# A change to a kernel

A Trainium2 kernel in Tile. Each change is traced through the code before it is run; then its result is given, and at the end why.

## The inputs

From the reference program:

~~~python
D_MODEL = 1024
BATCH = 1
SEQ = 128
DEPTH = 2
DEC_BATCH = 1
DEC_SEQ = 512
PAST_LEN = 128
GRID_W = 64
GROUP_W = D_MODEL // 4
HEAD_DIM = 64
DA_HEADS = GROUP_W // HEAD_DIM
DA_QK = HEAD_DIM // 2
DA_V = HEAD_DIM
MLA_HEADS = GROUP_W // HEAD_DIM
MLA_NOPE = HEAD_DIM
MLA_ROPE = HEAD_DIM // 2
MLA_V = HEAD_DIM
MLA_Q_LORA = GROUP_W
MLA_KV_LORA = GROUP_W // 2
NA_HEADS = GROUP_W // HEAD_DIM
NA_DIM = HEAD_DIM
NA_KR = 8
NA_KC = 16
CONV_CH = GROUP_W
CONV_W = 31
D_FF = 4 * D_MODEL
ROPE_BASE = 10000.0
QBLK = 128
EPS = 1e-6
N_MOD = 6
IN_SIZES = (2 * DA_HEADS * DA_QK, 2 * DA_HEADS * DA_QK, DA_HEADS * DA_V,
            MLA_Q_LORA, MLA_KV_LORA, MLA_ROPE,
            NA_HEADS * NA_DIM, NA_HEADS * NA_DIM, NA_HEADS * NA_DIM,
            2 * CONV_CH)
IN_COLS = sum(IN_SIZES)
IN_OFFSETS = tuple(int(o) for o in np.cumsum(IN_SIZES)[:-1])
MIX_OUT = DA_HEADS * DA_V + MLA_HEADS * MLA_V + NA_HEADS * NA_DIM + CONV_CH
~~~

The reference program's inputs, by name, type and shape:

~~~text
x_prompt: float32 [1, 128, 1024]
x_sample: float32 [1, 512, 1024]
c: float32 [1, 1024]
cache_da_k: float32 [1, 2, 4, 128, 64]
cache_da_v: float32 [1, 2, 4, 128, 64]
cache_mla_ckv: float32 [1, 2, 128, 128]
cache_mla_krope: float32 [1, 2, 128, 32]
cache_na_k: float32 [1, 2, 4, 128, 64]
cache_na_v: float32 [1, 2, 4, 128, 64]
c_ctx: float32 [1024]
w_mod: float32 [2, 1024, 6144]
b_mod: float32 [2, 6144]
g_norm_mix: float32 [2, 1024]
g_norm_ff: float32 [2, 1024]
w_in: float32 [2, 1024, 2464]
da_lambda_q1: float32 [2, 32]
da_lambda_k1: float32 [2, 32]
da_lambda_q2: float32 [2, 32]
da_lambda_k2: float32 [2, 32]
g_da_subln: float32 [2, 64]
g_mla_q: float32 [2, 256]
w_mla_qup: float32 [2, 256, 384]
g_mla_kv: float32 [2, 128]
w_mla_kvup: float32 [2, 128, 512]
na_rpb: float32 [2, 4, 15, 31]
conv_dw: float32 [2, 31, 256]
conv_b: float32 [2, 256]
conv_ln_g: float32 [2, 256]
conv_ln_b: float32 [2, 256]
w_out: float32 [2, 1024, 1024]
w_ff1: float32 [2, 1024, 4096]
w_ff2: float32 [2, 4096, 1024]
g_final: float32 [1024]
~~~

## The kernel

This version passes the check below. Parts that the changes do not touch are left out, as marked.

~~~python
import contextlib
import math
import numpy as np
import concourse.bass as bass
import concourse.tile as tile
from concourse import mybir
F32 = mybir.dt.float32
F32R = mybir.dt.float32r
AF = mybir.ActivationFunctionType
ALU = mybir.AluOpType
AX = mybir.AxisListType
L = 2
T = 640
# ... lines 14 to 23 left out
C_BMOD, C_GMIX, C_GFF, C_DW, C_DB = 0, 48, 56, 64, 126
C_LNG, C_LNB, C_GQ, C_GKV, C_GSUB, NCOL = 128, 130, 132, 134, 135, 136
SH1, SC1, G1, SH2, SC2, G2 = range(6)
# ... lines 27 to 33 left out
F_AT, F_SIZE = _addresses([
    ("x", 20480), ("rope", 4096), ("ident", 512), ("ones", 512), ("bones", 512), ("cols", 2 * NCOL * 4),
    ("gfin", 32), ("mods", 768), ("gs", 128), ("dwh", 248), ("lnh", 16), ("gda", 8),
    ("lam", 64), ("eps", 4), ("sm", 256), ("sq", 80),
    ("c", 8192), ("e", 12800), ("edge", 2048), ("raw", 12288), ("conv", 10960),
    ("mla", 11264), ("tmp", 6144),
# ... lines 40 to 44 left out
A_AT, A_SIZE = _addresses([("va", 6144), ("vb", 6144), ("pt", 5120), ("edge", 2048), ("cr", 512)])
B_AT, B_SIZE = _addresses([("na", 11264), ("da", 11264)])
RATE = (2700,1000,700,900,440)
MODT = 34
# ... lines 49 to 51 left out
PL = (0, 15, 22, 24, 27, 26, 34, 34, 41, 46, 59, 25, 28, 58, 63, 18, 23)
# ... lines 53 to 58 left out
BGP = (100,100,100,100,100)
# ... lines 60 to 65 left out
KINDS = ("D", "D")
# ... lines 67 to 69 left out
class Builder:
    def __init__(self, tc, sb, ps, d):
# ... lines 72 to 79 left out
        self.bg, self.credit = [], 0
# ... lines 81 to 87 left out
        self.mods = self.F("mods", 0, 2, 2, 48)
        self.gs = self.F("gs", 0, 2, 2, 8)
        self.cb = self.F("c", 0, 2, 1024)
        self.norm_at("mla", 6144)
        self.hh = self.R("h", 0, 8, T)
        self.hl = self.R("h", 20480, 8, T)
        self.chains, self.clock = [], 0
        self.banks = [g[:, 0:512] for g in self.gb] + [s[:, a:a + 512] for a in (0, 512) for s in self.sb]
        self.ring = self.banks
        self.junk = None
# ... lines 98 to 111 left out
    def F(self, name, off, *shape):
        return self._view(self.fa, F_AT[name] + off, shape)
    def R(self, name, off, *shape):
        if name in O_AT:
            return self._view(self.ot, O_AT[name] + off, shape)
        return self._view(self.ra, R_AT[name] + off, shape)
    def norm_at(self, name, off):
        self.acc, self.rn = self.F(name, off, T), self.F(name, off + 2560, T)
    def g(self):
        self.gi += 1
        return self.ring[self.gi % len(self.ring)]
# ... lines 123 to 136 left out
    def A(self, name, off, *shape):
        return self._view(self.at, A_AT[name] + off, shape)
# ... lines 139 to 143 left out
    def col(self, l, c, n=1):
        return self.F("cols", (l * NCOL + c) * 4, n)
    def mod(self, l, v, which):
        return self.mods[:, l, v, which * 8:which * 8 + 8]
# ... lines 148 to 150 left out
    def table(self, name):
        load = self.nc.scalar.preload_act_table_set(name)
        for b in self.users:
            self.after(load, b)
        self.users = [load]
# ... lines 156 to 158 left out
    def split(self, hi, lo, src, lo_eng=None):
        nc = self.nc
        nc.scalar.copy(hi, src)
        (lo_eng or nc.gpsimd).tensor_tensor(out=lo, in0=src, in1=hi.bitcast(F32), op=ALU.subtract)
    def w_raw(self, n):
        return self.F("raw", 4096 * (n % 3), 1024) if n != 3 else self.R("oa", 0, 1024)
# ... lines 165 to 169 left out
    def w_hl(self, n):
        i = self.w_slot(n)
        if i < 2:
            return self.R("w", 4096 * i, 1024), self.R("w", 8192 + 4096 * i, 1024)
# ... lines 174 to 179 left out
    def w_cut(self):
        while self.w_split < min(self.w_load, self.ng):
            n = self.w_split
            i = self.w_slot(n)
            if self.held[i] or (i > 1 and self.we is None):
# ... lines 185 to 188 left out
            for j, s in enumerate((slice(0, 512), slice(512, 1024))):
# ... lines 190 to 209 left out
    def fill(self, ns):
        self.credit = min(self.credit + ns, 2500)
        while self.bg and self.credit >= self.bg[0][0]:
            self.credit -= self.bg[0][0]
            self.next_bg()
    @contextlib.contextmanager
    def later(self, by):
        p = self.tc.cur_priority
        self.tc.cur_priority = p + by
        yield
        self.tc.cur_priority = p
    def next_bg(self):
        _, step, by = self.bg.pop(0)
        with self.later(by), (self.tc.issue_after(self.mark.ins) if self.mark and PACE else contextlib.nullcontext()):
            step()
    def chain(self, gen, name=None):
        self.chains.append([gen, 0, name])
    def tick(self, ns=0):
        self.clock += ns
        for ch in list(self.chains):
            if ch[1] <= self.clock:
                wait = next(ch[0], END)
                if wait is END:
# ... lines 233 to 236 left out
    def finish_chains(self, name=None):
        for ch in list(self.chains):
            if name in (None, ch[2]):
                for _ in ch[0]:
                    pass
                self.chains.remove(ch)
    def drain(self, left=0):
        while len(self.bg) > left:
            self.next_bg()
    def mod_load(self, l, j, slot):
        self.nc.sync.dma_start(slot, self.d["wmod"][l, j])
    def mod_dot(self, l, j, slot, v):
        self.nc.vector.tensor_tensor_reduce(
            out=self.junk, in0=slot, in1=self.cb[:, v], scale=1.0, scalar=0.0,
            op0=ALU.mult, op1=ALU.add, accum_out=self.mods[:, l, v, j:j + 1])
    def mod_bias(self, l, which):
        nc = self.nc
        for v in range(2):
            nc.vector.tensor_tensor(out=self.mod(l, v, which), in0=self.mod(l, v, which),
                                    in1=self.col(l, C_BMOD + which * 8, 8), op=ALU.add)
    def mod_gain(self, l, site):
        nc = self.nc
        which, g = (SC1, C_GMIX) if site == 0 else (SC2, C_GFF)
        for v in range(2):
            nc.vector.scalar_tensor_tensor(out=self.gs[:, site, v], in0=self.mod(l, v, which), scalar=1.0,
                                           in1=self.col(l, g, 8), op0=ALU.add, op1=ALU.mult)
    def sumsq(self, m, h, eng):
        nc = self.nc
        t0, t1 = HALF[h]
        sq = self.tmp(t1 - t0) if m else self.acc[:, t0:t1]
        nc.scalar.activation(sq, self.x[:, m, t0:t1], AF.Square)
        self.sum_add()
        if m:
            self.squares = (eng, self.acc[:, t0:t1], sq)
    def sum_add(self):
        if self.squares:
            eng, acc, sq = self.squares
            eng.tensor_tensor(out=acc, in0=acc, in1=sq, op=ALU.add)
# ... lines 275 to 298 left out
    def norm(self, l, site, h):
# ... lines 300 to 302 left out
        yield
        sh = SH1 if site == 0 else SH2
        prev = None
        def low(k, t):
            for v, a, b in self.spans(h):
                nc.vector.scalar_tensor_tensor(out=self.hl[:, k, a:b], in0=t[:, a - t0:b - t0],
                                               scalar=self.mod(l, v, sh)[:, k:k + 1],
                                               in1=self.hh[:, k, a:b].bitcast(F32), op0=ALU.add, op1=ALU.subtract)
        for k in range(8):
# ... lines 312 to 320 left out
            if k < 7:
                yield
        low(*prev)
    def resid(self, l, which, m, h, ps):
        nc = self.nc
        t0, _ = HALF[h]
        for v, a, b in self.spans(h):
            xs = self.x[:, m, a:b]
            self.mark = nc.vector.scalar_tensor_tensor(out=xs, in0=ps[:, a - t0:b - t0], scalar=self.mod(l, v, which)[:, m:m + 1],
                                           in1=xs, op0=ALU.mult, op1=ALU.add)
    def conv_g(self, c):
        return self.F("conv", 2800 * c, 700)
    def conv_y(self, c):
        return self.F("conv", 5600 + 2680 * c, 670)
# ... lines 335 to 339 left out
    def conv_cols(self, l):
        nc = self.nc
        nc.vector.tensor_scalar(out=self.F("dwh", 0, 62), in0=self.col(l, C_DW, 62), scalar1=0.5, scalar2=None, op0=ALU.mult)
        nc.vector.tensor_scalar(out=self.F("lnh", 0, 4), in0=self.col(l, C_LNG, 4), scalar1=0.5, scalar2=None, op0=ALU.mult)
    def conv_taps(self, l, c):
# ... lines 345 to 347 left out
        def first():
            nc.vector.tensor_scalar(out=y, in0=g[:, 0:670], scalar1=dwh[:, c, 0:1],
                                    scalar2=self.col(l, C_DB + c), op0=ALU.mult, op1=ALU.add)
        def tap(j):
            nc.vector.scalar_tensor_tensor(out=y, in0=g[:, j:j + 670], scalar=dwh[:, c, j:j + 1],
                                           in1=y, op0=ALU.mult, op1=ALU.add)
        self.bg.append((450, first, BGP[l]))
        for j in range(1, 31):
            self.bg.append((780, lambda j=j: tap(j), BGP[l]))
        if c == 1:
            self.bg.append((0, lambda: self.chain(self.conv_finish(l, (self.R("oa", 0, 2, T), self.R("oa", 5120, 2, T)))), 0))
    def conv_finish(self, l, dst):
# ... lines 360 to 362 left out
        z = [self.F("conv", 2560 * c, T) for c in range(2)]
        lnh = self.F("lnh", 0, 2, 2)
        ys = self.F("conv", 0, 670)
        nc.gpsimd.tensor_tensor(out=ys, in0=y[0], in1=y[1], op=ALU.add)
        for _ in range(CY):
            yield
        ps = [self.g(), self.g()]
        for b, (u0, u1, _) in enumerate(seq):
            nc.tensor.matmul(ps[b][:, 0:u1 - u0], self.ones, ys[:, u0:u1], start=True, stop=True)
        for c in range(2):
            for b, (u0, u1, _) in enumerate(seq):
                nc.vector.scalar_tensor_tensor(out=y[c][:, u0:u1], in0=ps[b][:, 0:u1 - u0], scalar=-1.0 / 256,
                                               in1=y[c][:, u0:u1], op0=ALU.mult, op1=ALU.add)
        yield
# ... lines 377 to 379 left out
        nc.gpsimd.tensor_tensor(out=z[0], in0=z[0], in1=z[1], op=ALU.add)
        for _ in range(CZ):
            yield
        r = [self.F("e", 6144, 512), self.A("cr", 0, 128)]
        ps = [self.g(), self.g()]
        for b, (u0, u1, t0) in enumerate(seq):
            nc.tensor.matmul(ps[b][:, 0:u1 - u0], self.ones, z[0][:, t0:t0 + u1 - u0], start=True, stop=True)
        for b, (u0, u1, t0) in enumerate(seq):
            self.rsq(r[b], ps[b][:, 0:u1 - u0], 1.0 / 256)
        yield
        for c in range(2):
            for b, (u0, u1, t0) in enumerate(seq):
                nc.vector.tensor_tensor(out=z[c][:, t0:t0 + u1 - u0], in0=y[c][:, u0:u1], in1=r[b], op=ALU.mult)
            nc.vector.tensor_scalar(out=z[c], in0=z[c], scalar1=lnh[:, 0, c:c + 1], scalar2=lnh[:, 1, c:c + 1],
                                    op0=ALU.mult, op1=ALU.add)
            yield
# ... lines 396 to 400 left out
        yield
        for c in range(2):
            nc.vector.scalar_tensor_tensor(out=z[c], in0=th[c], scalar=1.0, in1=z[c], op0=ALU.add, op1=ALU.mult)
        yield
        for c in range(2):
# ... lines 406 to 409 left out
            yield
    def rope(self, dst, src, t0, n, rows=slice(0, 128)):
        nc = self.nc
        sh = self.tmp(n)[rows]
        nc.vector.stream_shuffle(sh, src, SHUF)
        nc.vector.tensor_tensor(out=dst, in0=src, in1=self.cosT[rows, t0:t0 + n], op=ALU.mult)
        nc.gpsimd.tensor_tensor(out=sh, in0=sh, in1=self.sinT[rows, t0:t0 + n], op=ALU.mult)
        nc.gpsimd.tensor_tensor(out=dst, in0=dst, in1=sh, op=ALU.add)
# ... lines 418 to 420 left out
    def pieces(self, evac):
        wv = self.w_get(128)
        for h, (t0, t1) in enumerate(HALF):
# ... lines 424 to 428 left out
            yield
    def conv_evac(self, l, c, part):
        nc = self.nc
        def evac(h, ps):
            t0, t1 = HALF[h]
            if part == "b":
                self.tabled(nc.scalar.activation(self.F("conv", 5600 + 2680 * c, T)[:, t0:t1], ps[:, 0:t1 - t0], AF.Tanh, scale=0.5))
                return
            th = self.F("conv", 5600 + 2680 * c, T)
# ... lines 438 to 440 left out
            nc.vector.scalar_tensor_tensor(out=out, in0=th[:, t0:t0 + nl].rearrange("p (w r) -> p w r", r=8), scalar=1.0,
                                           in1=ps[:, 0:nl].rearrange("p (w r) -> p w r", r=8), op0=ALU.add, op1=ALU.mult)
            if t1 > NLAT:
                nc.vector.scalar_tensor_tensor(out=g[:, 557:685], in0=th[:, 512:640], scalar=1.0,
                                               in1=ps[:, nl:t1 - t0], op0=ALU.add, op1=ALU.mult)
                self.conv_taps(l, c)
        return evac
    def in_conv(self, l, chain):
# ... lines 449 to 453 left out
        for k in range(8):
            next(chain, None)
# ... lines 456 to 464 left out
    def v(self, name):
        return self.A("va" if name == "na" else "vb", 0, 6, 256)
    def in_v(self, l, name):
# ... lines 468 to 473 left out
        kr = self.F("mla", 0, 256)
        if da:
            nc.gpsimd.memset(kr, 0.0)
        for k0, k1 in ((0, 3), (3, 6), (6, 8)) if da else ((0, 4), (4, 8)):
            wv = self.w_get(n)
            for j in range(5):
# ... lines 480 to 483 left out
                if k1 == 8:
                    if da:
                        nc.scalar.copy(kr[:, 64 + 32 * j:96 + 32 * j], acc[j][:, 256:288])
                    nc.scalar.copy(v[:, 5 if j == 4 else j], acc[j][:, 0:256])
# ... lines 488 to 492 left out
    def in_kr(self, l, src):
# ... lines 494 to 499 left out
        nc.scalar.copy(kr[64:96, 640:768], ps[64:96, NLAT:T])
        nc.sync.dma_start(self.d["mkr"][l], kr[64:96, 640:768])
        for t in (0, 256):
            self.rope(kr[64:96, t:t + 256], ps[64:96, t:t + 256], t, 256, rows=slice(64, 96))
# ... lines 504 to 507 left out
    def na_evac(self, l, p, kind):
        nc = self.nc
        def evac(h, ps):
# ... lines 511 to 516 left out
            nc.scalar.copy(k[:, t0:t0 + nl], ps[:, 0:nl])
            if t1 > NLAT:
                nc.scalar.copy(k[:, 640:768], ps[:, nl:t1 - t0])
                nc.sync.dma_start(self.d["nak"][l, :, p], k[:, 640:768])
        return evac
    def da_evac(self, l, p, kind):
        nc = self.nc
        def evac(h, ps):
# ... lines 525 to 527 left out
            if t1 > NLAT:
                c0 = 512 if kind == "q" else 640
                nc.scalar.copy(dst[:, c0:c0 + 128], ps[:, nl:t1 - t0])
# ... lines 531 to 534 left out
    def mla_raw(self):
        return self.F("mla", 0, 2, T), self.F("mla", 5120, KEYS), self.F("mla", 8192, KEYS)
    def lora_norm(self, srcs, gains, scale):
# ... lines 538 to 540 left out
        for s in srcs:
            sq = self.tmp(n)
            nc.scalar.activation(sq, s, AF.Square)
            sqs.append(sq)
        if len(sqs) > 1:
            nc.gpsimd.tensor_tensor(out=sqs[0], in0=sqs[0], in1=sqs[1], op=ALU.add)
        for _ in range(3):
            yield
# ... lines 549 to 554 left out
    def in_mla(self, l):
# ... lines 556 to 558 left out
        def ev_q(i):
            def evac(h, ps):
                t0, t1 = HALF[h]
                nc.scalar.copy(qd[:, i, t0:t1], ps[:, 0:t1 - t0])
            return evac
        def ev_kv(h, ps):
            t0, t1 = HALF[h]
            nl = min(t1, NLAT) - t0
            nc.scalar.copy(ckv[:, t0:t0 + nl], ps[:, 0:nl])
            if t1 > NLAT:
                nc.scalar.copy(ckv[:, 640:768], ps[:, nl:t1 - t0])
        def lora():
            for t0, t1 in HALF:
                yield from self.lora_norm([qd[:, 0, t0:t1], qd[:, 1, t0:t1]],
                                          [self.col(l, C_GQ), self.col(l, C_GQ + 1)], 1.0 / 256)
                yield
            for t0, t1 in ((0, 256), (256, 512), (640, 768)):
                yield from self.lora_norm([ckv[:, t0:t1]], [self.col(l, C_GKV)], 1.0 / 128)
                yield
            nc.sync.dma_start(self.d["mckv"][l], ckv[:, 640:768])
            self.split(*self.mla_cn(), ckv)
        yield from self.pieces(ev_q(0))
        yield from self.pieces(ev_q(1))
        yield from self.pieces(ev_kv)
        self.da_cut(0)
        self.chain(self.da_stacks(0))
        self.chain(lora())
# ... lines 586 to 588 left out
    def turn_out(self, u):
        self.pti += 1
        n = u["nb"] * 128
        u["pt"] = self.A("pt", 2560 * (self.pti % 2), n)
        self.nc.scalar.copy(u["pt"], u["t"][:, 0:n])
    def pv(self, u, p, vals):
        u["o"] = self.g()[:, 0:128]
        for b, v in enumerate(vals):
            self.nc.tensor.matmul(u["o"], v[:, p * 128:p * 128 + 128] if v.shape[1] > 128 else v, u["pt"][:, b * 128:b * 128 + 128],
                                  start=b == 0, stop=b == len(vals) - 1)
    def o_copy(self, u, h, i, row):
        r = slice(64 * (h % 2), 64 * (h % 2) + 64)
        self.nc.scalar.copy(row[r, i * 128:i * 128 + 128], u["o"][r])
    def o_split(self, u, h, i):
        r, c = slice(64 * (h % 2), 64 * (h % 2) + 64), slice(i * 128, i * 128 + 128)
        hi, lo = (self.R("ob", off, 2, T)[r, h // 2, c] for off in (0, 5120))
# ... lines 605 to 613 left out
    def edge(self, p):
        return self.F("edge", 0, 4, 128) if p else self.A("edge", 0, 4, 128)
# ... lines 616 to 627 left out
    def na_unit(self, l, h, i, orow):
        nc = self.nc
        p, r0 = h // 2, 64 * (h % 2)
        rows = slice(r0, r0 + 64)
        q = self.qk_q("na", p)[rows, i * 128:i * 128 + 128]
        k = self.qk_k("na", p)[rows]
# ... lines 634 to 649 left out
        def mx():
# ... lines 651 to 653 left out
            else:
                kind = (0, 1, 1, 2)[i]
                nc.vector.tensor_tensor_reduce(out=u["s_"], in0=u["s_"], in1=self.na_bias(kind), scale=-1.0,
                                               scalar=3e38, op0=ALU.add, op1=ALU.min, accum_out=m)
# ... lines 658 to 697 left out
    def stk(self, mm):
        return self.R("h", 5632 * mm, T), self.R("h", 5632 * mm + 2560, KEYS)
    def da_hl(self):
        return [self.R("h", 22528 + o, n) for o, n in ((0, T), (2560, T), (5120, KEYS), (8192, KEYS))]
# ... lines 702 to 708 left out
    def da_stacks(self, p):
        for par in range(2):
            yield from self.da_stack(p, par)
    def da_stack(self, p, par):
        nc = self.nc
        qh, ql, kh, kl = (a.bitcast(F32) for a in self.da_hl())
        for mm in (2 * par, 2 * par + 1):
            rows = slice(32 * mm, 32 * mm + 32)
            sq, sk = (a.bitcast(F32) for a in self.stk(mm))
            for b in range(4):
                to = slice(32 * b, 32 * b + 32)
                nc.sync.dma_start(sq[to], (qh, qh, ql, ql)[b][rows])
                nc.sync.dma_start(sk[to], (kh, kl, kh, kl)[b][rows])
                if b % 2:
                    yield
    def da_unit(self, l, h, i, orow):
# ... lines 725 to 728 left out
        sq = self.F("sq", 40 * (h // 2 % 2), 5, 2)
# ... lines 730 to 747 left out
        def sc():
# ... lines 749 to 755 left out
            nc.vector.scalar_tensor_tensor(out=e1, in0=e2, scalar=r, in1=e1, op0=ALU.mult, op1=ALU.add)
            nc.gpsimd.tensor_scalar(out=sq[:, i, h % 2:h % 2 + 1], in0=s[:, 0:1], scalar1=s[:, 0:1], scalar2=64.0 * EPS,
# ... lines 758 to 765 left out
    def pipeline(self, l, hooks):
# ... lines 767 to 770 left out
        rows = [self.F("conv", 5120 + 2560 * p, T) for p in range(2)]
# ... lines 772 to 774 left out
        for t in range(n + depth):
            if t < n:
                make, h, i = order[t]
                units.append(make(l, h, i, rows[h // 2]))
            for p in PROGRAM:
                if p == "|":
                    yield t
# ... lines 782 to 788 left out
                if stage == "oc" and make == self.da_unit and h % 2 == 1 and i == 4:
                    self.chain(self.da_finish(l, h // 2, rows[h // 2]), "da")
            if t in hooks:
                hooks[t]()
    def da_finish(self, l, p, row):
        nc = self.nc
        o = (self.R("oa", 0, 2, T), self.R("oa", 5120, 2, T))
        sq = self.F("conv", 0, T)
        nc.scalar.activation(sq, row, AF.Square)
        eb = self.F("conv", 2560, T)
        src = self.F("sq", 40 * p, 10)
        nc.gpsimd.tensor_copy(eb.rearrange("p (a b) -> p a b", b=64), src.unsqueeze(2).to_broadcast([128, 10, 64]))
        for _ in range(5):
            yield
        for t0, t1 in ((0, 512), (512, 640)):
            ps = self.g()
            nc.tensor.matmul(ps[:, 0:t1 - t0], self.bones, sq[:, t0:t1], start=True, stop=False)
            for t in range(t0, t1, 128):
                nc.tensor.matmul(ps[:, t - t0:t - t0 + 128], eb[:, t:t + 128], self.ident, start=False, stop=t + 128 == t1)
            r = sq[:, t0:t1]
            self.tabled(nc.scalar.activation(r, ps[:, 0:t1 - t0], AF.Ln, scale=1.0 / 64))
            nc.scalar.activation(r, r, AF.Exp, scale=-0.5)
        yield
        nc.vector.scalar_tensor_tensor(out=row, in0=row, scalar=self.F("gda", 4 * l, 1), in1=sq,
                                       op0=ALU.mult, op1=ALU.mult)
        yield
        self.split(o[0][:, p], o[1][:, p], row)
    def out_pieces(self, l, regs, ngran, mt, last=False):
        kt = 2 * len(regs)
        mv = [(self.R(r, 0, 2, T), self.R(r, 5120, 2, T)) for r in regs]
# ... lines 819 to 827 left out
        def after(m, h, ps):
            self.resid(l, G1, m, h, ps)
            if last:
                self.sumsq(m, h, self.nc.gpsimd if h or m < PM else self.nc.vector)
        if last:
            ws = [self.w_get(width) for _ in range(ngran)]
            for h in range(2):
                for gi, wv in enumerate(ws):
                    for mm in range(mt):
# ... lines 837 to 842 left out
                        yield
# ... lines 844 to 846 left out
        for gi in range(ngran):
            wv = self.w_get(width)
            for mm in range(mt):
                for h in range(2):
# ... lines 851 to 855 left out
                    yield
    def mla_cn(self):
        return self.R("h", 33792, KEYS), self.R("h", 36864, KEYS)
    def kv_up(self, l):
# ... lines 860 to 866 left out
        for p in range(2):
            for c0 in (0, 384):
                ps = self.g()
                wc = slice(p * 128, p * 128 + 128)
                self.mm3(ps[:, 0:384], (w[0][:, wc], w[1][:, wc]), (cn[0][:, c0:c0 + 384], cn[1][:, c0:c0 + 384]), True, True)
                nc.scalar.copy(self.mk[0:64, 2 * p, c0:c0 + 384], ps[0:64, 0:384])
                nc.vector.tensor_copy(self.mk[0:64, 2 * p + 1, c0:c0 + 384], ps[64:128, 0:384])
                yield
        v = self.v("na")
        for j in range(6):
# ... lines 877 to 881 left out
            nc.scalar.copy(v[:, j], ps)
            yield
    def q_up(self, l):
        nc = self.nc
        qd = self.mla_raw()[0]
        qn = (self.R("ob", 0, 2, T), self.R("ob", 5120, 2, T))
# ... lines 888 to 890 left out
        for _ in range(4):
            yield
        wv = self.w_get(384)
        rot = self.tmp(T)
        for m in (2, 0, 1):
            for h, (t0, t1) in enumerate(HALF):
# ... lines 897 to 906 left out
                yield
# ... lines 908 to 911 left out
    def ff_lead(self, l):
        self.norm_at("conv", 0)
        for self.out_n in range(1, 9):
            next(self.out)
            yield
    def hid(self, c, m):
        if c % 2:
            return self.R("oa", 2560 * m, T), self.R("ob", 2560 * m, T)
# ... lines 920 to 943 left out
    def outer(self, ws, ps, h, k):
        t0, t1 = HALF[h]
        for i, wv in enumerate(ws):
# ... lines 947 to 957 left out
    def ff1_start(self, l):
# ... lines 959 to 962 left out
        for pair in range(2):
            ws += [self.w_get(128) for _ in range(2)]
            ps = self.banks[6:]
            if pair == 0:
                self.ring = self.banks[:6]
# ... lines 968 to 980 left out
        self.ring = self.banks
# ... lines 982 to 988 left out
            self.mm3(ps[:, 0:t1 - t0], (wv[0][:, k, cols], wv[1][:, k, cols]), (hi[:, t0:t1], lo[:, t0:t1]), k == 0, k == 3)
        return ps
    def ff2(self, l, c, q):
        wv = self.w_get(256)
        for h in range(2):
            for mm in range(2):
                m = 2 * q + mm
                ps = self.ff2_piece(l, c, wv, m, mm, h)
                if h == 1 and mm == 1:
                    self.w_done()
                self.resid(l, G2, m, h, ps)
            self.tick(1200)
    def ff2_end(self, l, c, chain):
        ws = [self.w_get(256) for _ in range(4)]
        for h in range(2):
            for q in range(4):
                for mm in range(2):
                    m = 2 * q + mm
                    ps = self.ff2_piece(l, c, ws[q], m, mm, h)
                    if h == 1 and mm == 1:
                        self.w_done()
                    self.resid(l, G2, m, h, ps)
                    self.sumsq(m, h, self.nc.vector)
                    if h == 1:
                        for _ in range((LEADM, LEADF)[l].count(m)):
                            next(chain)
        if l + 1 < L:
            self.sum_add()
    def lam(self, l):
        nc = self.nc
        lv = self.A("cr", 0, 2, 2, 32)
        nc.sync.dma_start(self.A("cr", 0, 128), self.d["lamv"][l].partition_broadcast(128))
        pr = self.tmp(64).rearrange("p (a b) -> p a b", b=32)
        nc.gpsimd.tensor_tensor(out=pr, in0=lv[:, :, 0], in1=lv[:, :, 1], op=ALU.mult)
        sm = self.small(2)
        nc.vector.tensor_reduce(out=sm, in_=pr, axis=AX.X, op=ALU.add)
        nc.scalar.activation(sm, sm, AF.Exp)
        init = 0.8 - 0.6 * math.exp(-0.3 * l)
        lam = self.F("lam", 4 * l, 1)
        nc.vector.tensor_tensor(out=lam, in0=sm[:, 1:2], in1=sm[:, 0:1], op=ALU.subtract)
        nc.vector.tensor_scalar(out=lam, in0=lam, scalar1=-init, scalar2=None, op0=ALU.add)
        nc.vector.tensor_scalar(out=self.F("gda", 4 * l, 1), in0=self.col(l, C_GSUB), scalar1=1.0 - init, scalar2=None,
                                op0=ALU.mult)
    def start(self):
        nc, d = self.nc, self.d
        self.table(TABLE_TANH)
        ct = self.F("sq", 0, 8, 2)
        nc.sync.dma_start(ct, d["ct"])
        nc.scalar.dma_start(self.F("ident", 0, 256), d["cst"][:, 1024:1280])
        for l in range(L):
            nc.gpsimd.dma_start(self.F("cols", l * NCOL * 4, NCOL), d["cols"][l])
# ... lines 1040 to 1046 stand in the diff
        for k in range(8):
            if k == XPOS:
                for i in range(2):
                    self.mod_load(0, js[i], ring[i])
            nc.sync.dma_start(self.x[:, k], d["xT"][:, k])
        if XPOS == 8:
            for i in range(2):
                self.mod_load(0, js[i], ring[i])
        for _ in range(4):
            self.w_dma()
        nc.vector.memset(self.eps, EPS)
        nc.vector.tensor_reduce(out=sel, in_=self.ident.rearrange("p (g r) -> p r g", r=32)[:, 0:2], axis=AX.X, op=ALU.add)
        gain = self.gs[:, 1, 0]
        nc.vector.scalar_tensor_tensor(out=gain, in0=self.col(0, C_BMOD + SC1 * 8, 8), scalar=1.0, in1=self.col(0, C_GMIX, 8),
                                       op0=ALU.add, op1=ALU.mult)
        th = self.small(4 * 4).rearrange("p (a b) -> p a b", b=2)
        self.tabled(nc.scalar.activation(th, ct, AF.Tanh, scale=0.5))
        self.table(TABLE_LN)
        nc.vector.tensor_scalar(out=th, in0=th, scalar1=0.5, scalar2=0.5, op0=ALU.mult, op1=ALU.add)
        nc.vector.tensor_tensor(out=ct, in0=ct, in1=th, op=ALU.mult)
        for v in range(2):
            for k in range(8):
                nc.tensor.transpose(self.sb[1 + v][:, k * 128:k * 128 + 128], ct[:, k, v:v + 1].to_broadcast([128, 128]), self.ident)
        seq = ((0, 0, NLAT), (1, NLAT, T))
        ps = [self.gb[1][:, 0:NLAT], self.sb[0][:, 0:T - NLAT]]
        first = 0 if SUMS[0] == "D" else 1
        bufs = [self.F(*p, T) for p in (("tmp", 0), ("tmp", 3072), ("mla", 6144), ("conv", 8192))]
        for k in range(8):
            sq = bufs[k % 4]
            nc.scalar.activation(sq, self.x[:, k], AF.Square)
            if k % 2 and SUMS[k // 2] == "V":
                nc.vector.tensor_tensor(out=sq, in0=bufs[k % 4 - 1], in1=sq, op=ALU.add)
            if k % 2 or SUMS[k // 2] == "D":
                for v, a, b in seq:
                    nc.tensor.matmul(ps[v], self.ones, sq[:, a:b], start=k == first, stop=k == 7)
        for v in range(2):
            for j, a in enumerate((0, 512)):
                if CB[2 * v + j] == "A":
                    nc.scalar.copy(self.cb[:, v, a:a + 512], self.sb[1 + v][:, a:a + 512])
                else:
                    nc.vector.tensor_copy(self.cb[:, v, a:a + 512], self.sb[1 + v][:, a:a + 512])
        for v, a, b in seq:
            self.rsq(self.rn[:, a:b], ps[v], 1.0 / 1024)
        pm = self.gb[0][:, 0:32].rearrange("p (a b) -> p a b", b=2)
        acc = [self.sb[0][:, 0:512], self.sb[0][:, 512:1024], self.sb[1][:, 0:512], self.sb[1][:, 512:1024]]
        acb = [self.gb[1], self.sb[2][:, 0:512], self.sb[2][:, 512:1024], self.gb[0]]
        ws = [self.w_get(128) for _ in range(4)]
        def conv(i, h, k):
            ps = (acb if h else acc)[i]
            t0, t1 = HALF[h]
            self.mm3(ps[:, 0:t1 - t0], (ws[i][0][:, k], ws[i][1][:, k]), (self.hh[:, k, t0:t1], self.hl[:, k, t0:t1]),
                     k == 0, k == 7)
        def dots(k):
            part = self.sb[2][:, 512 * (k % 2):512 * (k % 2) + 256]
            for i in (2 * k, 2 * k + 1):
                w = ring[i % n].rearrange("p (a b) -> p a b", b=128)
                c0 = 128 * (i % 2)
                for kt in range(8):
                    g = 32 * (kt % 4)
                    nc.tensor.matmul(part[g:g + 2, c0:c0 + 128], ct[:, kt], w[:, kt], start=kt < 4, stop=kt > 3)
                if 2 <= i < 16 - n:
                    self.mod_load(0, js[i + n], ring[i % n])
            nc.scalar.copy(rows[k % 2], part)
        def gather(k):
            for i in (2 * k, 2 * k + 1):
                c0 = 128 * (i % 2)
                nc.tensor.matmul(pm[:, i], rows[k % 2][:, c0:c0 + 128], sel, start=True, stop=True)
        def norm(k):
            i, j = 2 * k, 2 * k + 1
            m = self.mods[:, 0, :, js[j]]
            nc.vector.tensor_scalar(out=m, in0=pm[:, j], scalar1=self.col(0, C_BMOD + js[j]), scalar2=None, op0=ALU.add)
            nc.vector.tensor_scalar(out=self.gs[:, 0, :, k], in0=pm[:, i], scalar1=self.col(0, C_GMIX + k),
                                    scalar2=gain[:, k:k + 1], op0=ALU.mult, op1=ALU.add)
            t = bufs[k % 4]
            for v, a, b in seq:
                sh = self.mod(0, v, SH1)[:, k:k + 1]
                nc.vector.scalar_tensor_tensor(out=t[:, a:b], in0=self.x[:, k, a:b], scalar=self.gs[:, 0, v, k:k + 1],
                                               in1=self.rn[:, a:b], op0=ALU.mult, op1=ALU.mult)
                nc.scalar.activation(self.hh[:, k, a:b], t[:, a:b], AF.Identity, bias=sh)
            return t
        def low(k, t):
            for v, a, b in seq:
                nc.vector.scalar_tensor_tensor(out=self.hl[:, k, a:b], in0=t[:, a:b],
                                               scalar=self.mod(0, v, SH1)[:, k:k + 1],
                                               in1=self.hh[:, k, a:b].bitcast(F32), op0=ALU.add, op1=ALU.subtract)
        dots(0)
        self.w_cut()
        for i in range(2, n + 2):
            self.mod_load(0, js[i], ring[i % n])
        gather(0)
        dots(1)
        for k in range(8):
            t = norm(k)
            if k < 7:
                gather(k + 1)
            if k < 6:
                dots(k + 2)
            low(k, t)
            for i in range(4):
                conv(i, 0, k)
# ... lines 1147 to 1152 stand in the diff
        self.conv_zero()
        self.conv_cols(0)
        self.table(TABLE_TANH)
        evs = [self.conv_evac(0, i // 2, "ba"[i % 2]) for i in range(4)]
        for i in range(4):
            evs[i](0, acc[i])
        for i in range(4):
            for k in range(8):
                conv(i, 1, k)
# ... lines 1162 to 1167 stand in the diff
        n = len(ring)
        state = {"loaded": 0}
        def load():
            i = state["loaded"]
            if i < len(js):
                self.mod_load(l, js[i], ring[i % n])
                state["loaded"] += 1
        def job(i, v):
            if i == 0 and v == 0:
                for _ in range(n):
                    load()
            w = ring[i % n]
            if kinds[i % len(kinds)] == "D":
                self.mod_dot(l, js[i], w, v)
            else:
                p = w if v else prod
                nc.gpsimd.tensor_tensor(out=p, in0=w, in1=self.cb[:, v], op=ALU.mult)
                nc.scalar.activation(p, p, AF.Copy, accum_out=self.mods[:, l, v, js[i]:js[i] + 1])
            if v == 0:
                return
            load()
            if js[i] % 8 == 7:
                self.mod_bias(l, js[i] // 8)
                if js[i] // 8 == SC2:
                    self.mod_gain(l, 1)
        return [(1150 if kinds[i % len(kinds)] == "D" else 0, lambda i=i, v=v: job(i, v), by) for i in range(len(js)) for v in range(2)]
    def mix(self, l):
        nc, d = self.nc, self.d
        if l == 0:
            self.start()
        else:
            self.conv_zero()
# ... lines 1200 to 1209 stand in the diff
        self.in_v(l, "na")
        for p in range(2):
# ... lines 1212 to 1219 stand in the diff
        self.ring = self.gb
        def rest():
            for p in range(2):
                nc.sync.dma_start(self.qk_k("da", p)[:, 512:640], d["cdak"][l, :, p])
                yield from self.pieces(self.da_evac(l, p, "q"))
                yield from self.pieces(self.da_evac(l, p, "k"))
            yield from self.in_mla(l)
        plan = [(PL[0], PL[1], rest(), 14), (PL[15], PL[16], self.out_pieces(l, ["oa"], 2, 4), 16), (PL[3], PL[4], self.kv_up(l), 10), (PL[5], PL[6], self.out_pieces(l, ["ob"], 2, 4), 16),
                (PL[7], PL[8], self.q_up(l), 10), (PL[9], PL[10], self.out_pieces(l, ["oa"], 2, 4), 16),
                (PL[13], PL[14], self.ff_lead(l), 8)]
        hooks = {PL[2]: lambda: self.da_cut(1), PL[11]: lambda: self.chain(self.da_stack(1, 0)),
# ... lines 1231 to 1241 stand in the diff
            for job in [j for j in plan if t >= j[2]]:
                done, pos, t0, t1, gen, n = job
                if pos == 0 and t0 == PL[9]:
                    self.finish_chains("da")
                pos += 1
                while done < n and done * (t1 - t0) * 3 < pos * n:
                    next(gen)
                    done += 1
                job[:2] = done, pos
                if done == n:
                    for _ in gen:
                        pass
                    plan.remove(job)
            self.tick(RATE[3 if t < MODT else 4])
        self.drain()
        self.finish_chains()
    def ff(self, l):
        nc = self.nc
        self.ring = self.banks
        self.junk = self.F("e", 0, 1024)
        ring = [self.F("e", 4096, 1024), self.F("e", 8192, 1024), self.F("mla", 0, 1024)]
        self.bg = []
        if l + 1 < L:
            self.bg = self.mod_jobs(l, [G2], ring, BGP[4]) + self.mod_jobs(l + 1, range(6), ring, BGP[4])
        self.ff1_start(l)
        self.drain(min(len(self.bg), 96))
        for c in range(1, 8):
            for q in range(4):
                self.ff1(c, q)
                self.ff2(l, c - 1, q)
        self.drain()
        self.table(TABLE_LN)
        self.norm_at("mla", 6144)
        if l + 1 < L:
            self.mod_gain(l + 1, 0)
            self.lead = self.norm(l + 1, 0, 0)
        else:
            self.lead = self.final(0)
        self.ff2_end(l, 7, self.lead)
        if l + 1 == L:
            self.last_square = True
            second = self.final(1)
            next(second)
            for _ in self.lead:
                pass
            for _ in second:
                pass
    def final(self, h):
        nc = self.nc
        gf = self.F("gfin", 0, 8)
        t0, t1 = HALF[h]
        r = self.rms_r(h)
        yield
        done = 0
        for k in range(8):
# ... lines 1297 to 1301 left out
            yield
# ... lines 1303 to 1334 left out
_INS = {
    "xT": (128, 8, T), "ct": (128, 8, 2), "wg": (L, NGRAN, 128, 1024), "wmod": (L, 48, 128, 1024), "cols": (L, 128, NCOL),
# ... lines 1337 to 1354 left out
def _bias_layout(rpb):
# ... lines 1356 to 1364 left out
    for kind, tile_i in enumerate((0, 1, 3)):
# ... lines 1366 to 1371 left out
def _layout(a):
    perm = np.arange(512).reshape(8, 64).T.reshape(-1)
    x = np.concatenate([a["x_sample"][0][perm], a["x_prompt"][0]], axis=0)
    colsP = lambda v: v.reshape(-1, 128).T
    wg = np.zeros((L, NGRAN, 128, 1024), np.float32)
    cols = np.empty((L, 128, NCOL), np.float32)
    for l in range(L):
# ... lines 1379 to 1381 left out
        def gran(w):
            k, n = w.shape
            g.append(w.reshape(k // 128, 128, n).transpose(1, 0, 2).reshape(128, -1))
        def mt(base, i):
            gran(win[:, base + i * 128:base + i * 128 + 128])
        for c in range(2):
            mt(off[9] + 256, c)
            mt(off[9], c)
        def vv(base):
            gran(win[0:512, base:base + 256])
            gran(win[512:1024, base:base + 256])
        vv(off[8])
        for p in range(2):
            mt(off[6], p)
            mt(off[7], p)
        wkr = np.concatenate([win[:, off[2]:off[2] + 256], win[:, off[5]:off[5] + 32]], axis=1)
        for k in (0, 384, 768):
            gran(wkr[k:k + 384])
        for p in range(2):
            mt(off[0], p)
            mt(off[1], p)
        mt(off[3], 0)
        mt(off[3], 1)
        mt(off[4], 0)
        wo = a["w_out"][l]
        for q in range(2):
            gran(wo[768:1024, q * 512:q * 512 + 512])
        gran(a["w_mla_kvup"][l].reshape(128, 4, 2, 64).transpose(0, 2, 1, 3).reshape(128, 512))
        for q in range(2):
            gran(wo[512:768, q * 512:q * 512 + 512])
        qup = a["w_mla_qup"][l].reshape(256, 4, 96)
        gran(np.concatenate([qup[:, :, 0:64].reshape(256, 256), qup[:, :, 64:96].reshape(256, 128)], axis=1))
        for base in (0, 256):
            for q in range(2):
                gran(wo[base:base + 256, q * 512:q * 512 + 512])
        f1, f2 = a["w_ff1"][l], a["w_ff2"][l]
        for c in range(9):
            for q in range(4):
                if c < 8:
                    m = c * 4 + q
                    gran(f1[:, m * 128:m * 128 + 128])
                if c > 0:
                    gran(f2[(c - 1) * 512:c * 512, q * 256:q * 256 + 256])
        assert len(g) == NGRAN
        for i, t in enumerate(g):
            wg[l, i, :, :t.shape[1]] = t
        dw = a["conv_dw"][l]
        cols[l] = np.concatenate([
            colsP(a["b_mod"][l]), colsP(a["g_norm_mix"][l]), colsP(a["g_norm_ff"][l]), dw[:, 0:128].T, dw[:, 128:256].T,
            colsP(a["conv_b"][l]), colsP(a["conv_ln_g"][l]), colsP(a["conv_ln_b"][l]), colsP(a["g_mla_q"][l]),
            colsP(a["g_mla_kv"][l]), np.tile(a["g_da_subln"][l], 2)[:, None]], axis=1)
    wmod = a["w_mod"].reshape(L, 1024, 48, 128).transpose(0, 2, 3, 1)
# ... lines 1434 to 1439 stand in the diff
        "xT": x.reshape(T, 8, 128).transpose(2, 1, 0), "wg": wg,
        "ct": np.stack([a["c"][0], a["c_ctx"]]).reshape(2, 8, 128).transpose(2, 1, 0), "wmod": wmod, "cols": cols,
        "lamv": np.concatenate([a["da_lambda_q1"], a["da_lambda_k1"], a["da_lambda_q2"], a["da_lambda_k2"]], axis=1),
        "gfin": colsP(a["g_final"]), "cst": _constants(), "nab": _bias_layout(a["na_rpb"]),
        "cdak": pairs(a["cache_da_k"]), "cdav": vals(a["cache_da_v"]), "cckv": a["cache_mla_ckv"][0].transpose(0, 2, 1),
        "ckr": a["cache_mla_krope"][0].transpose(0, 2, 1), "cnak": pairs(a["cache_na_k"]), "cnav": vals(a["cache_na_v"]),
    }
def kernel(**inputs):
    import concourse.bacc as bacc
    from concourse.bass_utils import run_bass_kernel_spmd
    a = {k: np.asarray(v) for k, v in inputs.items()}
    arrays = {f"in_{k}": np.ascontiguousarray(v) for k, v in _layout(a).items()}
    nc = bacc.Bacc("TRN2", target_bir_lowering=False, num_devices=1)
    d = {}
    for k, s in _INS.items():
        assert arrays[f"in_{k}"].shape == s, (k, arrays[f"in_{k}"].shape, s)
        d[k] = nc.dram_tensor(f"in_{k}", s, F32, kind="ExternalInput").ap()
    for k, s in _OUTS.items():
        d[k] = nc.dram_tensor(f"out_{k}", s, F32, kind="ExternalOutput").ap()
    with tile.TileContext(nc, **TCK) as tc:
        with tc.tile_pool(name="sb", bufs=1) as sb, \
                tc.tile_pool(name="ps", bufs=1, space=bass.MemoryType.PSUM) as ps:
            Builder(tc, sb, ps, d).run()
    r = run_bass_kernel_spmd(nc, [arrays], core_ids=[0]).results[0]
    o = {k: r[f"out_{k}"] for k in _OUTS}
    y = o["y"].transpose(2, 1, 0).reshape(T, 1024)
    inv = np.arange(512).reshape(64, 8).T.reshape(-1)
    keys = lambda k: np.ascontiguousarray(
        k.reshape(L, 2, 64, 2, 128).transpose(0, 3, 1, 4, 2).reshape(1, L, 4, 128, 64))
    vals = lambda v: np.ascontiguousarray(v.reshape(L, 128, 4, 64).transpose(0, 2, 1, 3)[None])
    return (np.ascontiguousarray(y[512:][None]), np.ascontiguousarray(y[:512][inv][None]), keys(o["dak"]), vals(o["dav"]),
            np.ascontiguousarray(o["mckv"].transpose(0, 2, 1)[None]), np.ascontiguousarray(o["mkr"].transpose(0, 2, 1)[None]),
            keys(o["nak"]), vals(o["nav"]))
~~~

## The check

Each version is built for the chip and then run in the instruction-level simulator with its race detector on. The run must end, and the outputs must be finite and agree with the reference within bounds. A version can fail by a data race, a semaphore race, a deadlock, NaN or inf, wrong values, a read of memory that it has not written, or a refusal by the build. The simulator fills memory that was never written with NaN and refuses most reads of bytes that still belong to an earlier tile. Tile gives a tile its slot at its first write; tiles of one tag take their slots in the order in which the code first writes them, while other ready work may be reordered; a deadlock over slots is found when the kernel is built.

## Change 1, to the kernel above

~~~diff
--- before.py
+++ after.py
@@ -1040,7 +1040,8 @@
         ring = [self._view(self.at, 4096 * s, (1024,)) for s in range(4)] + [self.F("e", 4096 * s, 1024) for s in range(3)]
         ring += [self.R(r, a, 1024) for r, a in (("oa", 4096), ("ob", 0), ("ob", 4096))]
         rows = [self.F("conv", 1024 * s, 256) for s in range(2)]
-        sel = self.F("conv", 2048, 2)
+        self.ct, self.sel = ct, self.F("sq", 64, 2)
+        sel = self.sel
         js = [w * 8 + k for k in range(8) for w in (SC1, SH1)]
         n = len(ring)
         self.ng = 4
@@ -1147,6 +1148,7 @@
         self.ng = L * NGRAN
         for _ in range(3):
             self.w_dma()
+        self.chain(self.mod_rows(0, (G1, SC2, SH2)))
         nc.sync.dma_start(self.F("rope", 0, 1152), d["cst"][:, 0:1152])
         nc.sync.dma_start(self.F("bones", 0, 128), d["cst"][:, 1280:1408])
         nc.sync.dma_start(self.F("gfin", 0, 8), d["gfin"])
@@ -1162,6 +1164,43 @@
             self.w_done()
             evs[i](1, acb[i])
         self.table(TABLE_LN)
+    def mod_rows(self, l, whichs):
+        nc = self.nc
+        ring = [self.A("vb", 4096 * s, 2, 512) for s in range(3)] + [self.F("e", 0, 2, 512)]
+        ring += [self.F("mla", 4096 * s, 2, 512) for s in range(2)]
+        rows = [self.F("e", 4096 + 2048 * s, 512) for s in range(2)]
+        js = [w * 8 + 4 * i for w in whichs for i in range(2)]
+        tiles = [(j, i) for j in js for i in range(4)]
+        n = len(ring)
+        def load(t):
+            if t < len(tiles):
+                j, i = tiles[t]
+                nc.sync.dma_start(ring[t % n], self.d["wmod"][l, j + i].rearrange("p (a b) -> p a b", b=512))
+        for t in range(n):
+            load(t)
+        yield
+        for g, j in enumerate(js):
+            part = None
+            for half in range(2):
+                if part is None:
+                    part = self.g()
+                for i in (2 * half, 2 * half + 1):
+                    t = 4 * g + i
+                    for a in range(2):
+                        c0 = 64 * (i % 2) + 32 * a
+                        nc.tensor.matmul(part[c0:c0 + 32], self.ct[:, 2 * i + a].unsqueeze(1).to_broadcast([128, 16, 2]), ring[t % n][:, a], start=half == 0, stop=half == 1)
+                for i in (2 * half, 2 * half + 1):
+                    load(4 * g + i + n)
+                if half == 0:
+                    yield
+            nc.scalar.copy(rows[g % 2], part)
+            yield
+            for a in range(4):
+                nc.tensor.matmul(part[:, 2 * a:2 * a + 2], rows[g % 2][:, 128 * a:128 * a + 128], self.sel, start=True, stop=True)
+            nc.vector.tensor_tensor(out=self.mods[:, l, :, j:j + 4], in0=part[:, 0:8].rearrange("p (a v) -> p v a", v=2),
+                                    in1=self.col(l, C_BMOD + j, 4).unsqueeze(1).to_broadcast([128, 2, 4]), op=ALU.add)
+            if j // 8 == SC2 and j % 8 == 4:
+                self.mod_gain(l, 1)
     def mod_jobs(self, l, whichs, ring, by, kinds="D", prod=None):
         nc = self.nc
         js = [w * 8 + i for w in whichs for i in range(8)]
@@ -1200,10 +1239,6 @@
             self.conv_cols(l)
             self.in_conv(l, self.lead)
         self.swap(l, "bt")
-        if l == 0:
-            self.junk = self.F("e", 0, 1024)
-            self.bg = self.mod_jobs(0, [G1], [self.A("vb", 4096 * s, 1024) for s in range(3)], BGP[2], KINDS[0],
-                                    self.F("e", 4096, 1024)) + self.bg
         self.lam(l)
         for kind in range(3):
             self.na_bias_load(l, 0, kind)
@@ -1212,8 +1247,7 @@
             nc.sync.dma_start(self.qk_k("na", p)[:, 512:640], d["cnak"][l, :, p])
             self.mtile(self.na_evac(l, p, "q"))
             self.mtile(self.na_evac(l, p, "k"))
-        if l == 0:
-            self.drain(min(len(self.bg), 62))
+        self.finish_chains()
         self.edge_load(0)
         self.edge_load(1)
         self.in_v(l, "da")
@@ -1231,11 +1265,6 @@
                  PL[12]: lambda: self.chain(self.da_stack(1, 1))}
         hooks[DR] = self.drain
         hooks[60] = lambda: self.swap(l, "we")
-        if l == 0:
-            def mods():
-                self.junk = self.R("h", 33792, 1024)
-                self.bg = self.mod_jobs(0, [SC2, SH2], [self.F("mla", 4096 * s, 1024) for s in range(2)], BGP[3])
-            hooks[MODT] = mods
         self.out, self.out_n, self.norm_a = self.out_pieces(l, ["ob"], 2, 4, last=True), 0, self.norm(l, 1, 0)
         plan = [[0, 0, *p] for p in plan]
         for t in self.pipeline(l, hooks):
@@ -1434,6 +1463,8 @@
     wmod = np.ascontiguousarray(wmod)
     for j in (*range(SC1 * 8, SC1 * 8 + 8), *range(SH1 * 8, SH1 * 8 + 8)):
         wmod[0, j] = a["w_mod"][0, :, j * 128:j * 128 + 128].reshape(8, 128, 128).transpose(1, 0, 2).reshape(128, 1024)
+    for j in (*range(G1 * 8, G1 * 8 + 8, 4), *range(SC2 * 8, SC2 * 8 + 8, 4), *range(SH2 * 8, SH2 * 8 + 8, 4)):
+        wmod[0, j:j + 4] = a["w_mod"][0, :, j * 128:j * 128 + 512].reshape(4, 2, 128, 512).transpose(0, 2, 1, 3).reshape(4, 128, 1024)
     pairs = lambda k: k[0].reshape(L, 2, 2, 128, 64).transpose(0, 2, 4, 1, 3).reshape(L, 128, 2, 128)
     vals = lambda v: v[0].transpose(0, 2, 1, 3).reshape(L, 128, 256)
     return {
~~~

### Trace

1. Hunks in order.
   - `start`: `sel` moves from `conv`+2048 to `sq`+64 and is kept with `ct`.
   - After the norm loop: `self.chain(self.mod_rows(0, (G1, SC2, SH2)))`.
   - New `mod_rows`: a six-slot ring (three in `at` from `vb`, one at `e`+0, two at `mla`+0 and +4096), `rows` at `e`+4096 and +6144, one bank from `self.g()` per group, writes to `mods` and `gs`.
   - `mix`: the G1 jobs go, `drain(min(len,62))` becomes `finish_chains()`, and the SC2/SH2 hook goes.
   - `_layout`: `wmod[0]` is repacked for G1, SC2, SH2.

2. Does `sel` fit and survive? `ct = self.F("sq", 0, 8, 2)` is 64 bytes, so `sel` covers bytes 64..72 of the 80 in `sq`. Its first write is the `tensor_reduce` in `start`, before `gather(0)`. After `start`, the next printed writers of `sq` are in `da_unit`, which run in `pipeline`, after `finish_chains()`. The bytes hold until the chain ends. At `conv`+2048 the writes of `conv_evac` to `g` could have damaged them; the move removes that.

3. Weight layout. For j=16 (G1), the block of 1024 rows by 512 columns is reshaped to (4,2,128,512), then to (4,128,2,512). Entry j+i, part a therefore holds K rows of block 2i+a. The matmul uses `self.ct[:, 2 * i + a]` with `ring[t % n][:, a]`, so the K blocks match. `js` is 16,20,32,36,24,28, exactly the repacked indices. G2 of layer 0 and all of layer 1 keep the old layout and the old `mod_jobs`. No index is read in the wrong layout.

4. Accumulation, group 0. Half 0 takes i=0,1: c0 is 0,32,64,96, each with start=True. Half 1 takes i=2,3: the same four c0, start=False, stop=True. The Trainium skill's page on PSUM gives the zero region as one bank by the quadrants written, so four starts in four quadrants do not clear each other. Each quadrant sums two K blocks, eight in all. The contraction is always 128 partitions, so these are column tiles of one row tile.

5. Are all 128 rows of `part` written before the copy? The stationary operand is [128,16,2], 32 columns, so every output row of a quadrant receives v = row mod 2. `nc.scalar.copy(rows[g % 2], part)` reads only written words. `sel[p,r]` is 1 where p mod 32 = r, so `rows.T @ sel` takes one replica per quadrant and sums four. The result in columns 2a+v is the product for output column j*128+128a+p.

6. The four small matmuls write `part[:, 0:8]`, each with start and stop. A start clears bits and not data, so columns from earlier a stay. They overwrite `part` after the ACT copy read it; Tile orders that by bank. The final `tensor_tensor` has one PSUM input and a [128,2,4] shape on all three operands, which VectorE allows.

7. Operand legality. Stationary free size 32 and moving 512 fp32 keep the output at 32 by 512, one bank. A step-0 stationary of `ct` already occurs: `ct[:, k, v:v + 1].to_broadcast([128, 128])` in `transpose`. The new one has two free dims, and `unsqueeze(...).to_broadcast` is already used in `da_finish`. Whether the builder limits the stationary to one free dim is not printed; this remains a small risk.

8. Ring trips. There are 24 tiles and n=6. First: loads 0..5. Group 0 half 0 uses t=0,1 and then loads 6,7 into slots 0,1. Middle: group 3 half 0 uses t=12,13, slots 0,1, and loads 18,19. Last: group 5 half 1 uses t=22,23; `load(28)` and `load(29)` fail `t < len(tiles)`. Every reload is emitted after the matmuls that read its slot, so program order gives Tile the right dependency, and waits only point backwards.

9. Other users of the ring bytes. `vb`+12288 reaches through `pt` (5120) into 1024 bytes of `edge`, short of `cr`, so `lam` is clear. `edge_load` and `in_v(l, "da")` come after `finish_chains()`. `mla` 0..8192 overlaps the `acc` of `norm_at("mla", 6144)` and one of `bufs` in `start`, but the chain first advances after being appended, when those reads have been emitted. `kr` in `mla` is written in the later `in_v`. The removed jobs used the same `vb` and `e` 0..8192 across `na_bias_load`.

10. Can `conv_finish` interleave? Its `r[0]` is `e`+6144, the bytes of `rows[1]`, with a yield between write and read; both chains live at once would be harmful. It starts only after all 62 taps, about 47.7 µs of credit, while `credit` is capped at 2500 per fill. `mod_rows` has 13 yields; at one fill per step that allows at most about 32.5 µs. With the G1 jobs gone from the front of `bg`, the taps start earlier than before, but by this count they still end later. The tick-to-fill lines are left out, so this is close rather than proved.

11. Can `self.g()` hand out an open bank? `self.ring` is `self.banks`: gb plus six halves of sb, and `ps = self.banks[6:]` for pairs suggests eight. `part` is held for two steps. In `in_v` five accumulators appear to be held; a new group starts every second step, so three free banks serve groups 0..2. If a tick follows each j, group 3 comes at about the eighth tick, when acc[0] has been copied out in the second granule. The deciding lines are left out; the printed counts show no collision.

12. Consumers. G1 is read by `resid` in `out_pieces` and SC2/SH2 by `norm(l, 1, 0)`, all after `finish_chains()`. `mod_gain` runs at j=36, after both SC2 halves. `gain` in `gs[:, 1, 0]` was read in `start` before that overwrite. For l=1 the call only finishes live chains in emission order.

13. Weighing. No printed line gives a certain fault. The riskiest new access is `rows[1]` at `e`+6144 beside `conv_finish`, kept apart by the 780 ns taps under `min(self.credit + ns, 2500)` and by `finish_chains()`. Residual risks are bank rotation during `in_v` and the two-dim stationary. The forecast is a pass; wrong values would be the likeliest failure.

Verdict before the run: it passes the check (chance of passing: 73 in 100).

### Result

The version was refused by the build.

~~~text
AssertionError: matmul: the stationary operand (lhsT) lowers to [[23125, 128], [0, 16], [1, 2]], which must be a [K, M] pattern with exactly one free dimension (got 3 dims including the partition dim); slice or rearrange lhsT so its free dims merge (the compiler back end: "RHS AP can only have one free dimension")
  line 1245, in mix: self.in_v(l, "na")
  line 488, in in_v: self.tick(RATE[2 if da else 1])
  line 231, in tick: wait = next(ch[0], END)
  line 1191, in mod_rows: nc.tensor.matmul(part[c0:c0 + 32], self.ct[:, 2 * i + a].unsqueeze(1).to_broadcast([128, 16, 2]), ring[t % n][:, a], start=half == 0, stop=half == 1)
~~~

## Trying a fix

Step 7 left this open as a small risk: the stationary has two free dims. The message's [0, 16] and [1, 2] are the `unsqueeze(1)` broadcast and the v pair. A repair needs 32 contiguous columns per K block, holding values and not a step-0 view, so that every row of `part` stays written.

~~~diff
--- before.py
+++ after.py
@@ -1170,4 +1170,6 @@
         ring += [self.F("mla", 4096 * s, 2, 512) for s in range(2)]
         rows = [self.F("e", 4096 + 2048 * s, 512) for s in range(2)]
+        ctr = self.F("mla", 8192, 8, 32)
+        nc.vector.tensor_copy(ctr.rearrange("p k (r v) -> p k r v", v=2), self.ct.unsqueeze(2).to_broadcast([128, 8, 16, 2]))
         js = [w * 8 + 4 * i for w in whichs for i in range(2)]
         tiles = [(j, i) for j in js for i in range(4)]
@@ -1189,5 +1191,5 @@
                     for a in range(2):
                         c0 = 64 * (i % 2) + 32 * a
-                        nc.tensor.matmul(part[c0:c0 + 32], self.ct[:, 2 * i + a].unsqueeze(1).to_broadcast([128, 16, 2]), ring[t % n][:, a], start=half == 0, stop=half == 1)
+                        nc.tensor.matmul(part[c0:c0 + 32], ctr[:, 2 * i + a], ring[t % n][:, a], start=half == 0, stop=half == 1)
                 for i in (2 * half, 2 * half + 1):
                     load(4 * g + i + n)
~~~

`ctr[:, 2 * i + a]` is [128, 32] with one free dim, in the same v order, so `sel` still fits. The copy fills 1024 bytes at `mla`+8192, past both ring slots and inside the 11264; `start` has emitted its reads of `acc` and `rn` there, and `mla_raw` comes after `finish_chains()`. Risks are the three-free-dim copy, a left-out user of those bytes, and bank rotation in `in_v` that the refusal hid. A pass is likelier than not. Chance of passing: 77 in 100.

The patched version passed the check.

The run confirms that the patched version builds and passes with the new operand; it was not run on a chip. The patch cures the fault and keeps `mod_rows` whole. It gives up 1024 bytes of `mla` while the chain lives and adds one VectorE copy. That no left-out line uses those bytes at that time was a guess when the try was made. No other printed matmul has such a stationary operand. The try's words "needs 32 contiguous columns" ask too much: the message asks for exactly one free dim, and a single dim with a uniform step would also meet it.

## Why change 1 failed

The rule is the message's own: a stationary operand is a [K, M] pattern "with exactly one free dimension". Two free dims of more than one element each merge only if the outer step equals the inner span, here 2, and a repeat has step 0. Before the change, every printed stationary operand was a plain slice or, in the `transpose` of `start`, a single element repeated, which has one free dim.

On a chip. The build refuses this version, so no program exists and nothing reaches a chip.

The trace in hindsight. Step 7 failed. It reached the right operand and counted "two free dims", then left the limit as "a small risk" and leaned on two precedents. Neither matches. `ct[:, k, v:v + 1].to_broadcast([128, 128])` repeats a single element, so it lowers to one free dim. The `unsqueeze(2).to_broadcast([128, 10, 64])` in `da_finish` is the source of a `tensor_copy`, not a stationary operand; the matmul there takes the plain slice `eb[:, t:t + 128]`. The patched version follows that same pattern: the broadcast is the source of a copy, and the matmul reads the result.

Writing out the steps of the two dims would have shown that they do not merge. Steps 4 and 5, on the four quadrants and on every row of `part` being written, hold and carry over, since the operand keeps its 32 columns. Step 9 is wrong that the removed jobs used `e` 0..8192. `KINDS[0]` is "D", so each job ran `mod_dot`, which writes `junk` at `e` 0..4096, and the `prod` passed at `e`+4096 was never accessed. Those jobs are therefore no precedent for `rows` at `e`+4096 and +6144. This did not cause the refusal. Step 13 ranked wrong values as the likeliest failure, though the open legality question would be met earlier, at build.

To carry over. When a matmul's stationary operand is changed to a broadcast or any other view with several free dims, write its [step, count] list and check that the free dims merge into one; a repeat of a multi-element run, step 0 outside step 1, does not, whereas a repeat of one element does.
